# A change to a kernel

A Trainium2 kernel in raw Bass for eight cores. Each change is traced through the code before it is run; then its result is given, and at the end why.

## The inputs

From the reference program:

~~~python
D_MODEL = 1024
BATCH = 8
SEQ = 4096
DEPTH = 1
DEC_BATCH = 32
DEC_SEQ = 32
PAST_LEN = 2048
CHUNK = 64
N_PAST_CHUNKS = 8
N_BAND = N_PAST_CHUNKS + 1
D_CONV = D_MODEL // 2
D_ATT = D_MODEL - D_CONV
HEAD_DIM = 64
N_HEADS = D_ATT // HEAD_DIM
CONV_W = 3
REL_CLIP = 128
N_REL = 2 * REL_CLIP + 1
D_PLE = 256
EPS = 1e-6
SPLITS = (D_CONV, D_CONV, D_CONV, D_CONV, D_ATT, D_ATT, D_ATT, D_ATT)
D_IN = sum(SPLITS)
def setup_inputs(seed: int = 0) -> dict:
    key = jax.random.key(seed)
    ks = jax.random.split(key, 20)
    kv_win = min(N_PAST_CHUNKS * CHUNK, PAST_LEN)
    f32 = jnp.float32
    nrm = lambda k, shape, s: jax.random.normal(k, shape, f32) * s
    return {
        "x_prompt": nrm(ks[0], (BATCH, SEQ, D_MODEL), 1.0),
        "x_sample": nrm(ks[1], (DEC_BATCH, DEC_SEQ, D_MODEL), 1.0),
        "cache_k": nrm(ks[2], (DEPTH, DEC_BATCH, kv_win, N_HEADS, HEAD_DIM), 1.0),
        "cache_v": nrm(ks[3], (DEPTH, DEC_BATCH, kv_win, N_HEADS, HEAD_DIM), 1.0),
        "state_conv": nrm(ks[4], (DEPTH, DEC_BATCH, CONV_W - 1, D_CONV), 1.0),
        "p_prompt": nrm(ks[5], (DEPTH, BATCH, SEQ, D_PLE), 1.0),
        "p_sample": nrm(ks[6], (DEPTH, DEC_BATCH, DEC_SEQ, D_PLE), 1.0),
        "norm_in": 1.0 + nrm(ks[7], (DEPTH, D_MODEL), 0.02),
        "w_in": nrm(ks[8], (DEPTH, D_MODEL, D_IN), D_MODEL ** -0.5),
        "conv_w": nrm(ks[9], (DEPTH, CONV_W, D_CONV), CONV_W ** -0.5),
        "rel_bias": nrm(ks[10], (DEPTH, N_HEADS, N_REL), 0.5),
        "norm_conv": 1.0 + nrm(ks[11], (DEPTH, D_CONV), 0.02),
        "norm_att": 1.0 + nrm(ks[12], (DEPTH, D_ATT), 0.02),
        "w_out": nrm(ks[13], (DEPTH, D_CONV + D_ATT, D_MODEL), (D_CONV + D_ATT) ** -0.5),
        "ple_norm": 1.0 + nrm(ks[14], (DEPTH, D_MODEL), 0.02),
        "w_ple_gate": nrm(ks[15], (DEPTH, D_MODEL, D_MODEL), D_MODEL ** -0.5),
        "w_ple_proj": nrm(ks[16], (DEPTH, D_PLE, D_MODEL), D_PLE ** -0.5),
        "final_norm": 1.0 + nrm(ks[17], (D_MODEL,), 0.02),
    }
~~~

## The kernel

This version passes the check below. Parts that the changes do not touch are left out, as marked.

~~~python
import numpy as np
from contextlib import ExitStack
import concourse.bass as bass
import concourse.mybir as mybir
from concourse.bass_utils import run_bass_kernel_spmd
F32 = mybir.dt.float32
BF16 = mybir.dt.bfloat16
AF = mybir.ActivationFunctionType
ALU = mybir.AluOpType
D = 1024
NT = 33
SAMPLE = 0
EPS = 1e-6
N_CORES = 8
MASK = -1.0e30
RING = 6
XS = 5
NW = 50
KINDS = ("q", "k", "v", "a", "h", "c", "b", "z")
COL = {"h": 0, "b": 512, "c": 1024, "z": 1536, "q": 2048, "k": 2560, "v": 3072, "a": 3584}
W_IN = {"q": 8, "k": 8, "v": 16, "a": 16, "h": 24, "b": 24, "c": 32, "z": 32}
class Engine:
    def __init__(self, e):
        self.e, self.passed = e, {}
    def wait_ge(self, sem, n):
# ... lines 26 to 94 stand in the diff
def keys_to(n):
    return 544 if n == SAMPLE else 640
def slot_of(n):
    return 1 if n == SAMPLE else (n - 1) % RING
def key_pieces(n):
    out = []
    for b in range(keys_from(n) // 128, 5):
        r = ((n - 5 + b) % RING) * 128
        if out and out[-1][0] + out[-1][1] == 128 * b and out[-1][2] + out[-1][1] == r and 128 * b != 512:
            out[-1][1] += 128
        else:
            out.append([128 * b, 128, r])
# ... lines 107 to 114 stand in the diff
    do = lambda n, s: nc.dram_tensor(n, s, F32, kind="ExternalOutput").ap()
    xa = di("xa", [NT * 128, 1024]); pa = di("pa", [NT, 128, 256])
    ck = di("ck", [4, 128, 2048]); cv = di("cv", [4, 128, 2048])
    w_in = di("w_in", [1024, 4096]); w_out = di("w_out", [1024, 1024]); w_g = di("w_g", [1024, 1024]); w_p = di("w_p", [256, 1024])
    small = di("small", [128, 332]); rel = di("rel", [128, 2048]); final_norm = di("final_norm", [1024])
    ya_ = do("ya", [NT * 128, 1024]); ko = do("ko", [5, 128, 512]); vo = do("vo", [5, 128, 512])
    cp = do("cp", [128, 8]); csn = do("csn", [128, 32])
    es = ExitStack()
    with es:
        sbt = lambda n, s, d: es.enter_context(nc.sbuf_tensor(n, s, d))
        Win = sbt("Win", [128, 8, 4096], BF16)
        Wout = sbt("Wout", [128, 8, 1024], BF16)
# ... lines 127 to 132 left out
        KT = sbt("KT", [128, 4, RING * 128], BF16)
        V = sbt("V", [128, RING, 512], BF16)
        VN = sbt("VN", [32, 4, 512], BF16)
# ... lines 136 to 142 stand in the diff
        x1b = sbt("x1b", [128, 1024], BF16)
        xs1T = sbt("xs1T", [128, 2, 8, 128], BF16)
        Pe = sbt("Pe", [128, 2, 2, 640], BF16)
        PT = sbt("PT", [128, 2, 2, 5, 128], BF16)
# ... lines 147 to 153 stand in the diff
        sqc = sbt("sqc", [128, 512], BF16)
        sqa = sbt("sqa", [128, 512], BF16)
        kvst = sbt("kvst", [128, 512], F32)
# ... lines 157 to 174 stand in the diff
        s_small, s_tab, s_tab2, s_gf, s_cst, s_mask, s_g32, s_gf32 = (sem("i_" + n) for n in ("small", "tab", "tab2", "gf", "cst", "mask", "g32", "gf32"))
        s_wst = [sem(f"w_st{i}") for i in range(7)]
        s_wact, s_wdve = sem("w_act"), sem("w_dve")
        s_x = [sem(f"x_{i}") for i in range(XS)]
        s_sqx, s_rx0, s_rx, s_scx, s_xT = (sem("x_" + n) for n in ("sq", "r0", "r", "sc", "T"))
# ... lines 180 to 195 stand in the diff
        weights = []
        for c0 in (2048, 3072, 0, 1024):
            weights += [(w_in[d * 128:(d + 1) * 128, c0:c0 + 1024], Win[:, d, c0:c0 + 1024], "q" if c0 == 2048 else "in", d) for d in range(8)]
# ... lines 199 to 214 left out
        def bank_of(unit):
            return banks[TURN_NO[unit] % 3]
        def wait_turn(unit):
            i = TURN_NO[unit] - 3
            if i < 0:
                return
            what, n, j = TURNS[i]
            if what == "P":
                PE.wait_ge({"q": s_q, "k": s_k, "v": s_v, "a": s_a, "h": s_h, "c": s_u, "b": s_b, "z": s_z}[j], n + 1)
                if j == "k" and keeps(n):
                    PE.wait_ge(s_kf, kv_index(n) + 1)
                if j == "v" and keeps(n):
                    PE.wait_ge(s_vf, kv_index(n) + 1)
# ... lines 228 to 234 stand in the diff
                if n == 0:
# ... lines 236 to 244 stand in the diff
                        for d in range(8):
                            i = T_.matmul(bank[:, 128 * j:128 * j + 128], lhsT=Win[:, d, f:f + 128], rhs=X[:, d, :], start=(d == 0), stop=(d == 7), skip_group_check=True)
                i.then_inc(s_P[k], 1)
            def scores(n, j):
                PE.wait_ge(s_q, n + 1)
                PE.wait_ge(s_k, n + 1)
                PE.wait_ge(s_exp, 2 * (4 * n + j))
# ... lines 252 to 265 left out
                else:
# ... lines 267 to 271 left out
                    for e in range(2):
                        if n >= 5:
                            T_.matmul(scores_ps[:, e, 0:64], lhsT=ident[:], rhs=M0[:], start=False, stop=False, skip_group_check=True)
                        for T in (Thi, Tlo):
                            if n >= 2:
                                T_.matmul(scores_ps[:, e, 384:512], lhsT=ident[:], rhs=T[:, 2 * j + e, 0:128], start=False, stop=(T is Tlo), skip_group_check=True)
                            i = T_.matmul(scores_ps[:, e, 512:640], lhsT=ident[:], rhs=T[:, 2 * j + e, 128:256], start=False, stop=(T is Tlo), skip_group_check=True)
                i.then_inc(s_S, 1)
# ... lines 280 to 330 stand in the diff
                if n == 0:
                    wait_weights(PE, NW)
                PE.wait_ge(s_mT, 16 * (n + 1))
# ... lines 334 to 336 left out
            def embed(n, h):
                wait_turn(("p", n, h))
                bank = bank_of(("p", n, h))
# ... lines 340 to 343 left out
            PE.wait_ge(s_cst, 1)
            for what, n, j in PE_ORDER:
                if what == "P":
                    project(n, j)
                elif what == "S":
                    scores(n, j)
                elif what == "V":
# ... lines 351 to 360 stand in the diff
                    embed(n, j)
        def act_program():
            def cast(i):
# ... lines 364 to 366 left out
                if gain == "p":
                    S_.mul(out=dst, in_=place, mul=0.5).then_inc(s_wact, 1)
# ... lines 369 to 392 left out
            def keys(n):
                ACT.wait_ge(s_P["k"], n + 1)
                ACT.wait_ge(s_S, 4 * (n - 1))
                bank = bank_of(("P", n, "k"))
# ... lines 397 to 410 left out
            def copy_h(n):
                ACT.wait_ge(s_P["h"], n + 1)
                ACT.wait_ge(s_yc, n)
                S_.copy(out=ev[:, (3 * n + 1) % 2, :], in_=bank_of(("P", n, "h"))[:]).then_inc(s_h, 1)
            def tanh_z(n):
                ACT.wait_ge(s_P["z"], n + 1)
                ACT.wait_ge(s_a, n + 1)
                S_.activation(out=ev[:, (3 * n + 2) % 2, :], in_=bank_of(("P", n, "z"))[:], func=AF.Tanh, scale=0.5).then_inc(s_tz, 1)
            def square_conv(n):
                ACT.wait_ge(s_yc, n + 1)
# ... lines 421 to 439 stand in the diff
                ACT.wait_ge(s_rm, n + 1)
                ACT.wait_ge(s_sqm, n + 1)
                S_.activation(out=x1b[:], in_=xr[:, n % XS, :], func=AF.Copy, scale=st[:, n % 2, 3:4]).then_inc(s_scm, 1)
            def tanh_g(n, h):
                ACT.wait_ge(s_g, 2 * n + h + 1)
                ACT.wait_ge(s_gx, 2 * n + h)
                S_.activation(out=gt[:], in_=bank_of(("g", n, h))[:], func=AF.Tanh, scale=0.5).then_inc(s_gt, 1)
# ... lines 447 to 483 left out
        def dve_program():
# ... lines 485 to 500 left out
            def bias_table():
# ... lines 502 to 505 left out
                DVE.wait_ge(s_tab2, 1)
                V_.tensor_copy(out=Thi[:], in_=rst[:]).then_inc(s_tab2, 1)
                DVE.wait_ge(s_tab2, 2)
                V_.tensor_tensor(out=Tlo[:], in0=rst[:], in1=Thi[:], op=ALU.subtract).then_inc(s_tab2, 1)
            def values(n):
                DVE.wait_ge(s_P["v"], n + 1)
                DVE.wait_ge(s_PV, 4 * (n - 1))
# ... lines 513 to 519 stand in the diff
                DVE.wait_ge(s_h, n + 1)
                DVE.wait_ge(s_taps, n - 1)
                DVE.wait_ge(s_hist, n)
                bank, h = bank_of(("P", n, "c")), ev[:, (3 * n + 1) % 2, :]
                if n == SAMPLE:
                    view = lambda a: a.rearrange("p (j s t) -> p j s t", s=4, t=32)
                    for s in range(4):
                        i = V_.tensor_tensor(out=u[:, 0, :, 34 * s + 2:34 * s + 34], in0=view(bank[:])[:, :, s, :], in1=view(h)[:, :, s, :], op=ALU.mult)
                    i.then_inc(s_u, 1)
# ... lines 529 to 534 stand in the diff
                V_.tensor_tensor(out=ca[:], in0=bank_of(("P", n, "b"))[:], in1=ca[:], op=ALU.mult).then_inc(s_b, 1)
            def silu_z(n):
                z = ev[:, (3 * n + 2) % 2, :]
                DVE.wait_ge(s_tz, n + 1)
# ... lines 539 to 587 stand in the diff
            V_.memset(su[:], 1.0)
# ... lines 589 to 595 stand in the diff
            for what, n, j in DVE_ORDER:
                if what == "W":
                    cast(n)
                elif what == "tab":
                    bias_table()
                elif what == "v":
                    values(n)
                elif what == "a":
# ... lines 604 to 681 stand in the diff
                G_.memset(Tlo[0:64, :, 192:256], 0.0)
                G_.memset(M0[0:64, :], 0.0).then_inc(s_mask, 1)
                POOL.wait_ge(s_mask, 1)
                G_.memset(M0[64:128, :], MASK).then_inc(s_mask, 1)
                POOL.wait_ge(s_mask, 2)
            def final_gain():
                POOL.wait_ge(s_gf, 16)
# ... lines 689 to 695 left out
            def cache_values(j):
                POOL.wait_ge(s_PV, j)
                G_.dma_start(out=V[:, 2:6, :], in_=cv[j].rearrange("p (s t) -> p s t", t=512)).then_inc(s_cv, 16)
            POOL.wait_ge(s_cst, 2)
            cache_keys(0)
            cache_values(0)
            POOL.wait_ge(s_small, 16)
            for t in range(2):
                G_.tensor_copy(out=u[:, 0].rearrange("p j (s t) -> p j s t", t=34)[:, :, :, t], in_=scu[:, :, :, t])
# ... lines 705 to 722 stand in the diff
                    mask()
                elif what == "gf":
                    final_gain()
# ... lines 726 to 729 left out
        def sp_program():
            def load_weight(i):
                k, place = stage(i)
                for b in range(i - 1, -1, -1):
                    if STAGES[b] == k:
                        SP.wait_ge(s_wact if b % 2 == 0 else s_wdve, b // 2 + 1)
                        break
                Y_.dma_start(out=place, in_=weights[i][0]).then_inc(s_wst[k], 16)
            def load_x(n):
# ... lines 739 to 745 stand in the diff
                SP.wait_ge(s_P["z"], n - 1)
                Y_.dma_start_transpose(out=xsT[:, n % 2], in_=xsb[:]).then_inc(s_xT, 16)
# ... lines 748 to 756 stand in the diff
                if n < 2:
                    wait_weights(SP, NW)
# ... lines 759 to 765 stand in the diff
            def store_values(n):
                SP.wait_ge(s_vf, kv_index(n) + 1)
                Y_.dma_start(out=vo[kv_index(n)], in_=kvst[:]).then_inc(s_vo, 16)
            def store_conv(n):
                SP.wait_ge(s_cso, 1 if n == SAMPLE else 2)
                if n == SAMPLE:
                    Y_.dma_start(out=csn, in_=cso[:]).then_inc(s_co, 16)
# ... lines 773 to 779 left out
            for what, n, j in SP_ORDER:
                if what == "W":
                    load_weight(n)
                    if n == 7:
                        Y_.dma_start(out=rst[:].rearrange("p h x -> p (h x)"), in_=rel).then_inc(s_tab, 16)
                    if n == 23:
                        Y_.dma_start(out=gf[:], in_=bass.AP(final_norm.tensor, 0, [[0, 128], [1, 1024]])).then_inc(s_gf, 16)
                elif what == "x":
                    load_x(n)
                elif what == "Tx":
# ... lines 790 to 795 stand in the diff
                    store_y(n)
                elif what == "ko":
                    store_keys(n)
                elif what == "vo":
                    store_values(n)
                elif what == "co":
                    store_conv(n)
# ... lines 803 to 809 stand in the diff
        sp_program()
        pool_program()
        pe_program()
# ... lines 813 to 816 left out
def kernel(x_prompt, x_sample, cache_k, cache_v, state_conv, p_prompt, p_sample, norm_in, w_in, conv_w, rel_bias,
# ... lines 818 to 830 left out
    taps = f(conv_w)[0].reshape(3, 4, 128).transpose(2, 1, 0).reshape(128, 12)
# ... lines 832 to 846 left out
    R = res.results
# ... lines 848 to 850 left out
    ko = [R[c]["ko"].reshape(5, 128, 4, 128).transpose(0, 3, 2, 1).reshape(5, 128, 512) for c in range(N_CORES)]
    vo = [R[c]["vo"].reshape(5, 128, 512) for c in range(N_CORES)]
# ... lines 853 to 859 left out
~~~

## The check

Each version is built for the chip and then run in the instruction-level simulator with its race detector on. The run must end, and the outputs must be finite and agree with the reference within bounds. A version can fail by a data race, a semaphore race, a deadlock, NaN or inf, wrong values, a read of memory that it has not written, or a refusal by the build. The simulator fills memory that was never written with NaN and refuses most reads of bytes that still belong to an earlier tile. The race detector takes semaphore waits and drains, with what follows from them, as order. Queue order serves between TensorE's matmuls and transposes, except in the row-tile case below; on another engine it does not order a compute instruction's write after an earlier compute instruction's read, whatever the distance. It also counts as data races, when nothing orders them, two engines on one PSUM bank and 32-partition quadrant, reads included; two matmuls from different row tiles of one tiling mode into one bank and quadrant; and two Pool instructions in which different Q7 cores both read or both write the same 16 partitions, the cores being counted from each operand's start partition. A wait on an engine's compute instruction covers its earlier compute instructions. Most reads of SBUF or PSUM bytes last written under another tensor's name are refused, padding included.

## Change 1, to the kernel above

~~~diff
--- before.py
+++ after.py
@@ -26,69 +26,82 @@
         if n > 0 and self.passed.get(sem.name, 0) < n:
             self.passed[sem.name] = n
             self.e.wait_ge(sem, n)
-def at(n, slot):
-    return 8 * n + slot
+LENGTH = {"P": 1.8, "S": 0.7, "V": 0.6, "st": 0.1, "wo": 1.8, "g": 1.8, "p": 0.45}
 def score_slot(j):
     return 3.5 + 2 * j
-def weight_slot(i):
-    return (-2.5, 1.2, 3.3, 4.3)[i // 8] + 0.02 * (i % 8) if i < 32 else 5 + 12 * (i - 32) / 18
 def pe_order():
     out = []
     for n in range(NT):
-        out += [(at(n, s), "P", n, k) for s, k in enumerate(KINDS)]
+        out += [(8 * n + s, "P", n, k) for s, k in enumerate(KINDS)]
         for j in range(4):
-            out.append((at(n, score_slot(j)), "S", n, j))
-            out.append((at(n, score_slot(j) + 3.1), "V", n, j))
-        out.append((at(n, 13.7), "st", n, 0))
+            out.append((8 * n + score_slot(j), "S", n, j))
+            out.append((8 * n + score_slot(j) + 2.7, "V", n, j))
+        out.append((8 * n + 10.9, "st", n, 0))
         for h in range(2):
-            out.append((at(n, 14.1 + h), "wc", n, h))
-            out.append((at(n, 14.2 + h), "wa", n, h))
-            out.append((at(n, 18.2 + h), "g", n, h))
-            out.append((at(n, 18.3 + h), "p", n, h))
-    return [u[1:] for u in sorted(out, key=lambda u: u[0])]
+            out.append((8 * n + 14.6 + h, "wo", n, h))
+            out.append((8 * n + 18.7 + h, "g", n, h))
+            out.append((8 * n + 18.8 + h, "p", n, h))
+    return sorted(out, key=lambda u: u[0])
+SLOT = 3.5
+END, PE_ORDER, _t = {}, [], 0.0
+for _slot, *_u in pe_order():
+    _t = max(_t, SLOT * _slot) + LENGTH[_u[0]]
+    PE_ORDER.append(tuple(_u))
+    END[tuple(_u)] = _t
+def first(n):
+    return END["P", n, "q"] - LENGTH["P"]
+def weight_time(i):
+    begin = lambda u: END[u] - LENGTH[u[0]]
+    if i < 32:
+        return begin(("P", 0, "qvhc"[i // 8])) - 0.4 + 0.02 * (i % 8)
+    lo, hi, k, m = (END["P", 0, "z"], begin(("wo", 0, 0)), i - 32, 8) if i < 40 else (begin(("wo", 0, 0)), END["wo", 0, 1] + 3.0, i - 40, 10)
+    return lo + (hi - 0.5 - lo) * k / m
 def act_order():
-    out = [(weight_slot(i), "W", i, 0) for i in range(0, NW, 2)]
+    out = [(weight_time(i), "W", i, 0) for i in range(0, NW, 2)]
     for n in range(NT):
-        out += [(at(n, -5), "sqx", n, 0), (at(n, -4.2), "scx", n, 0)]
-        out += [(at(n, 0.9), "q", n, 0), (at(n, 1.9), "k", n, 0), (at(n, 2.95), "vf", n, 0), (at(n, 3.9), "a", n, 0),
-                (at(n, 4.9), "h", n, 0), (at(n, 7.9), "z", n, 0), (at(n, 8.6), "sqc", n, 0), (at(n, 13.3), "sqa", n, 0)]
-        out += [(at(n, score_slot(h // 2) + 0.5 + 0.3 * (h % 2)), "e", n, h) for h in range(8)]
-        out += [(at(n, 15.9), "sqm", n, 0), (at(n, 16.5), "scm", n, 0), (at(n, 19.0), "t", n, 0), (at(n, 20.0), "t", n, 1), (at(n, 21.0), "sqf", n, 0)]
+        t = first(n)
+        out += [(t - 17, "sqx", n, 0), (t - 14, "scx", n, 0)]
+        out += [(END["P", n, k], k, n, 0) for k in ("q", "k", "a", "h", "z")]
+        out += [(END["P", n, "v"] + 0.8, "vf", n, 0), (END["P", n, "z"] + 3.5, "sqc", n, 0)]
+        out += [(END["S", n, h // 2] + 1.5 + 0.8 * (h % 2), "e", n, h) for h in range(8)]
+        out += [(END["V", n, 3] + 1.3, "sqa", n, 0), (END["wo", n, 1] + 1.0, "sqm", n, 0), (END["wo", n, 1] + 3.0, "scm", n, 0)]
+        out += [(END["g", n, h], "t", n, h) for h in range(2)]
+        out += [(END["p", n, 1] + 2.5, "sqf", n, 0)]
     return [u[1:] for u in sorted(out, key=lambda u: u[0])]
 def dve_order():
-    out = [(weight_slot(i), "W", i, 0) for i in range(1, NW, 2)] + [(1.15, "tab", 0, 0)]
+    out = [(weight_time(i), "W", i, 0) for i in range(1, NW, 2)] + [(0.0, "tab", 0, 0)]
     for n in range(NT):
-        out += [(at(n, 2.9), "v", n, 0), (at(n, 4.0), "a", n, 0), (at(n, 5.9), "u", n, 0), (at(n, 6.95), "b", n, 0), (at(n, 8.0), "z", n, 0)]
-        out += [(at(n, score_slot(h // 2) + 0.25 + 0.3 * (h % 2)), "m", n, h) for h in range(8)]
-        out += [(at(n, score_slot(j) + 1.1), "nm", n, j) for j in range(4)]
-        out += [(at(n, 13.1), "ya", n, 0), (at(n, 14.0), "rd", n, 0)]
-        for h in range(2):
-            out += [(at(n, 14.6 + h), "m1", n, h), (at(n, 14.8 + h), "m2", n, h), (at(n, 19.4 + h), "gm", n, h)]
+        out += [(END["P", n, "v"], "v", n, 0), (END["P", n, "a"] + 0.7, "a", n, 0), (END["P", n, "c"], "u", n, 0), (END["P", n, "b"] + 0.1, "b", n, 0), (END["P", n, "z"] + 0.7, "z", n, 0)]
+        out += [(END["S", n, h // 2] + 0.8 * (h % 2), "m", n, h) for h in range(8)]
+        out += [(END["st", n, 0], "rd", n, 0), (END["V", n, 3], "y", n, 0), (END["V", n, 3] + 2.8, "ys", n, 0)]
+        out += [(END["wo", n, h], "m1", n, h) for h in range(2)] + [(END["p", n, h] + 0.1, "gm", n, h) for h in range(2)]
+        out += [(END["p", n, 1] + 4.5, "fin", n, 0)]
     return [u[1:] for u in sorted(out, key=lambda u: u[0])]
 def pool_order():
-    out = []
+    out = [(0.1, "mask", 0, 0), (20.0, "gf", 0, 0)]
     for n in range(NT):
-        out += [(at(n, -4.6), "rx", n, 0), (at(n, 6.0), "taps", n, 0), (at(n, 14.05), "rr", n, 0), (at(n, 16.2), "rm", n, 0),
-                (at(n, 19.6), "gx", n, 0), (at(n, 20.6), "gx", n, 1), (at(n, 21.3), "rf", n, 0), (at(n, 21.4), "fin", n, 0), (at(n, 10), "pT", n, 0)]
-    out += [(at(0, 3.4), "mask", 0, 0), (at(0, 9.0), "gf", 0, 0)]
-    out += [(at(SAMPLE, score_slot(j) + 0.3), "ck", SAMPLE, j + 1) for j in range(3)]
-    out += [(at(SAMPLE, score_slot(j) + 3.3), "cv", SAMPLE, j + 1) for j in range(3)]
+        out += [(first(n) - 15.5, "rx", n, 0), (END["P", n, "c"] + 0.8, "hist", n, 0), (END["V", n, 3] + 2.0, "rr", n, 0), (END["wo", n, 1] + 2.2, "rm", n, 0),
+                (END["p", n, 0] + 0.9, "gx", n, 0), (END["p", n, 1] + 0.9, "gx", n, 1), (END["p", n, 1] + 3.7, "rf", n, 0), (first(n) + 20, "pT", n, 0)]
+    out += [(END["S", SAMPLE, j] + 0.3, "ck", SAMPLE, j + 1) for j in range(3)]
+    out += [(END["V", SAMPLE, j] + 0.3, "cv", SAMPLE, j + 1) for j in range(3)]
     return [u[1:] for u in sorted(out, key=lambda u: u[0])]
 def sp_order():
     before = lambda i: i - 6 if i < 42 else i - 3 if i >= 45 else 41
-    out = [(weight_slot(before(i)) + 0.01 if i >= 6 else -9, "W", i, 0) for i in range(NW)]
+    out = [(weight_time(before(i)) + 0.01 if i >= 6 else -40, "W", i, 0) for i in range(NW)]
     for n in range(NT):
-        out += [(at(n, -8.0), "x", n, 0), (at(n, -3.9), "Tx", n, 0), (at(n, 16.8), "Tm", n, 0), (at(n, 22.0), "y", n, 0)]
-        out += [(at(n, score_slot(h // 2) + 1.4 + 0.1 * (h % 2)), "TP", n, h) for h in range(8)]
-        if n == SAMPLE or n >= NT - 4:
-            out += [(at(n, 2.2), "ko", n, 0), (at(n, 3.2), "vo", n, 0)]
+        out += [(first(n) - 27 if n != 3 else END["wo", 0, 1] + 3.2, "x", n, 0), (first(n) - 12.5, "Tx", n, 0), (END["V", n, 3] + 3.3, "Ty", n, 0), (END["wo", n, 1] + 4.2, "Tm", n, 0), (END["p", n, 1] + 6.0, "y", n, 0)]
+        out += [(END["S", n, h // 2] + 2.4 + 0.8 * (h % 2), "TP", n, h) for h in range(8)]
+        if keeps(n):
+            out += [(END["P", n, "k"] + 0.7, "ko", n, 0), (END["P", n, "v"] + 1.5, "vo", n, 0)]
         if n == SAMPLE or n == NT - 1:
-            out.append((at(n, 8.0), "co", n, 0))
+            out.append((END["P", n, "c"] + 1.0, "co", n, 0))
         if n == SAMPLE:
-            out.append((at(n, 3.3), "vn", n, 0))
+            out.append((END["P", n, "v"] + 0.7, "vn", n, 0))
     return [u[1:] for u in sorted(out, key=lambda u: u[0])]
-PE_ORDER, ACT_ORDER, DVE_ORDER, POOL_ORDER, SP_ORDER = pe_order(), act_order(), dve_order(), pool_order(), sp_order()
-TURNS = [u for u in PE_ORDER if u[0] in ("P", "st", "wc", "wa", "g", "p")]
+def keeps(n):
+    return n == SAMPLE or n >= NT - 4
+ACT_ORDER, DVE_ORDER, POOL_ORDER, SP_ORDER = act_order(), dve_order(), pool_order(), sp_order()
+TURNS = [u for u in PE_ORDER if u[0] in ("P", "st", "wo", "g", "p")]
 TURN_NO = {u: i for i, u in enumerate(TURNS)}
 def keys_from(n):
     return 128 * max(0, 5 - n) if n != SAMPLE else 0
@@ -107,8 +120,6 @@
     return out
 def kv_index(n):
     return 0 if n == SAMPLE else 1 + n - (NT - 4)
-def keeps(n):
-    return n == SAMPLE or n >= NT - 4
 def build_program():
     nc = bass.Bass("TRN2", target_bir_lowering=False, dynamic_dma_scratch_size=4096)
     di = lambda n, s: nc.dram_tensor(n, s, F32, kind="ExternalInput").ap()
@@ -136,7 +147,9 @@
         QT = sbt("QT", [128, 2, 4, 128], BF16)
         zas = sbt("zas", [128, 2, 512], BF16)
         yc = sbt("yc", [128, 2, 512], BF16)
-        ya = sbt("yaT", [128, 2, 512], BF16)
+        yaT = sbt("yaT", [128, 2, 4, 128], BF16)
+        y32 = sbt("y32", [128, 512], F32)
+        yb = sbt("yb", [128, 512], BF16)
         xsT = sbt("xsT", [128, 2, 8, 128], BF16)
         xr = sbt("xr", [128, XS, 1024], F32)
         xsb = sbt("xsb", [128, 1024], BF16)
@@ -147,7 +160,6 @@
         ev = sbt("ev", [128, 2, 512], F32)
         u = sbt("u", [128, 2, 4, 136], F32)
         ca = sbt("ca", [128, 512], F32)
-        tb = sbt("tb", [128, 512], F32)
         gt = sbt("gt", [128, 512], F32)
         pT = sbt("pT", [128, 2, 2, 128], BF16)
         gf = sbt("gf", [128, 1024], F32)
@@ -157,18 +169,18 @@
         sml = sbt("sml", [128, 332], F32)
         ident = sbt("ident", [128, 128], BF16)
         pick = sbt("pick", [128, 128], BF16)
-        g32 = sbt("g32", [128, 16], F32)
+        g32 = sbt("g32", [128, 24], F32)
         gq = sbt("gq", [128, 8], F32)
         cso = sbt("cso", [128, 32], F32)
-        st = sbt("st", [128, 2, 8], F32)
+        st = sbt("st", [128, 2, 12], F32)
         nm = sbt("nm", [128, 2, 8], F32)
         su = sbt("su", [128, 2, 8], F32)
         ones = sbt("ones", [128, 8], BF16)
-        cst = sbt("cst", [128, 4], F32)
+        cst = sbt("cst", [128, 8], F32)
         scores_ps = es.enter_context(nc.psum_tensor("scores", [128, 2, 1024], F32))
         pv_ps = es.enter_context(nc.psum_tensor("pv", [128, 512], F32))
         banks = [es.enter_context(nc.psum_tensor(f"bk{i}", [128, 512], F32)) for i in range(3)]
-        gin, gy, gple = g32[:, 0:8], sml[:, 8:16], g32[:, 8:16]
+        gin, gy, gple = g32[:, 0:8], g32[:, 16:24], g32[:, 8:16]
         cw = sml[:, 24:36].rearrange("p (j t) -> p j t", t=3)
         scu = sml[:, 36:68].rearrange("p (j s t) -> p j s t", s=4, t=2)
         sem = lambda n: es.enter_context(nc.semaphore(n))
@@ -180,16 +192,16 @@
         s_P = {k: sem("P_" + k) for k in KINDS}
         s_q, s_k, s_kf, s_v, s_vf, s_ta, s_a, s_h, s_u, s_b, s_tz, s_z, s_yc, s_sqc = (
             sem("e_" + n) for n in ("q", "k", "kf", "v", "vf", "ta", "a", "h", "u", "b", "tz", "z", "yc", "sqc"))
-        s_hist, s_t0, s_t1, s_t2, s_t3, s_taps, s_cso = (sem("t_" + n) for n in ("hist", "0", "1", "2", "3", "taps", "cso"))
-        s_S, s_ttr, s_exp, s_rc, s_nm, s_PV, s_ya, s_sqa = (sem("a_" + n) for n in ("S", "ttr", "exp", "rc", "nm", "PV", "ya", "sqa"))
+        s_hist, s_t0, s_t1, s_taps, s_cso = (sem("t_" + n) for n in ("hist", "0", "1", "taps", "cso"))
+        s_S, s_max, s_exp, s_rc, s_PV, s_y32, s_sqa, s_ys, s_yT = (sem("a_" + n) for n in ("S", "max", "exp", "rc", "PV", "y32", "sqa", "ys", "yT"))
         s_PT = [sem(f"a_PT{i}") for i in range(2)]
         s_ck, s_cv, s_vn = sem("c_k"), sem("c_v"), sem("c_vn")
-        s_st, s_rd, s_rr, s_wc, s_wa, s_m1, s_m2 = (sem("m_" + n) for n in ("st", "rd", "rr", "wc", "wa", "m1", "m2"))
+        s_st, s_rd, s_ra0, s_rr, s_wo, s_m1 = (sem("m_" + n) for n in ("st", "rd", "ra0", "rr", "wo", "m1"))
         s_sqm, s_rm0, s_rm, s_scm, s_mT = (sem("m_" + n) for n in ("sq", "r0", "r", "sc", "T"))
         s_g, s_p, s_gt, s_gm, s_gx = (sem("g_" + n) for n in ("g", "p", "gt", "gm", "gx"))
         s_pT = [sem(f"g_pT{i}") for i in range(2)]
-        s_sqf, s_rf0, s_rf, s_f1, s_fin = (sem("f_" + n) for n in ("sq", "r0", "r", "1", "fin"))
-        s_y = [sem(f"y_{i}") for i in range(XS)]
+        s_sqf, s_rf0, s_rf, s_fin = (sem("f_" + n) for n in ("sq", "r0", "r", "fin"))
+        s_out = [sem(f"y_{i}") for i in range(XS)]
         s_ko, s_vo, s_co = sem("o_k"), sem("o_v"), sem("o_c")
         PE, ACT, DVE, POOL, SP = (Engine(x) for x in (nc.tensor, nc.scalar, nc.vector, nc.gpsimd, nc.sync))
         T_, S_, V_, G_, Y_ = nc.tensor, nc.scalar, nc.vector, nc.gpsimd, nc.sync
@@ -228,7 +240,7 @@
             elif what == "st":
                 PE.wait_ge(s_rd, n + 1)
             else:
-                PE.wait_ge({"wc": s_m1, "wa": s_m2, "g": s_gt, "p": s_gm}[what], 2 * n + j + 1)
+                PE.wait_ge({"wo": s_m1, "g": s_gt, "p": s_gm}[what], 2 * n + j + 1)
         def pe_program():
             def project(n, k):
                 wait_turn(("P", n, k))
@@ -236,9 +248,10 @@
                     wait_weights(PE, W_IN[k])
                 PE.wait_ge(s_xT, 16 * (n + 1))
                 bank, X = bank_of(("P", n, k)), xsT[:, n % 2]
-                if k == "v":
+                if k in ("v", "a"):
+                    f = COL[k]
                     for d in range(8):
-                        i = T_.matmul(bank[:], lhsT=X[:, d, :], rhs=Win[:, d, 3072:3584], start=(d == 0), stop=(d == 7))
+                        i = T_.matmul(bank[:], lhsT=X[:, d, :], rhs=Win[:, d, f:f + 512], start=(d == 0), stop=(d == 7))
                 else:
                     for j in range(4):
                         f = COL[k] + 128 * j
@@ -280,51 +293,45 @@
             def products(n, j):
                 PE.wait_ge(s_PT[j % 2], 32 * ((4 * n + j) // 2 + 1))
                 PE.wait_ge(s_v, n + 1)
-                PE.wait_ge(s_ya, n)
+                PE.wait_ge(s_y32, n)
                 if n == SAMPLE:
                     PE.wait_ge(s_cv, 16 * (j + 1))
                     PE.wait_ge(s_vn, 64)
-                    for s in range(4):
-                        out = lambda e: pv_ps[64 * e:64 * e + 64, 128 * j + 32 * s:128 * j + 32 * s + 32]
+                for e in range(2):
+                    c = 128 * j + 64 * e
+                    if n == SAMPLE:
                         for t in range(4):
-                            for e in range(2):
-                                T_.matmul(out(e), lhsT=V[:, 2 + s, 128 * t + 64 * e:128 * t + 64 * e + 64], rhs=PT[:, j % 2, e, t, 32 * s:32 * s + 32],
-                                          start=(t == 0), stop=False, skip_group_check=True)
-                        for e in range(2):
-                            i = T_.matmul(out(e), lhsT=VN[0:32, s, 128 * j + 64 * e:128 * j + 64 * e + 64], rhs=PT[0:32, j % 2, e, 4, 32 * s:32 * s + 32],
-                                          start=False, stop=True, skip_group_check=True, tile_position=(0, 64 * e))
-                else:
-                    b0 = keys_from(n) // 128
-                    for b in range(b0, 5):
-                        for e in range(2):
-                            i = T_.matmul(pv_ps[64 * e:64 * e + 64, 128 * j:128 * j + 128], lhsT=V[:, (n - 5 + b) % RING, 128 * j + 64 * e:128 * j + 64 * e + 64],
-                                          rhs=PT[:, j % 2, e, b, :], start=(b == b0), stop=(b == 4), skip_group_check=True)
+                            for s in range(4):
+                                T_.matmul(pv_ps[32 * s:32 * s + 32, c:c + 64], lhsT=PT[:, j % 2, e, t, 32 * s:32 * s + 32], rhs=V[:, 2 + s, 128 * t + 64 * e:128 * t + 64 * e + 64],
+                                          start=(t == 0), stop=False, skip_group_check=True, tile_position=(0, 32 * s))
+                        for s in range(4):
+                            i = T_.matmul(pv_ps[32 * s:32 * s + 32, c:c + 64], lhsT=PT[0:32, j % 2, e, 4, 32 * s:32 * s + 32], rhs=VN[0:32, s, c:c + 64],
+                                          start=False, stop=True, skip_group_check=True, tile_position=(0, 32 * s))
+                    else:
+                        b0 = keys_from(n) // 128
+                        for b in range(b0, 5):
+                            i = T_.matmul(pv_ps[:, c:c + 64], lhsT=PT[:, j % 2, e, b, :], rhs=V[:, (n - 5 + b) % RING, c:c + 64],
+                                          start=(b == b0), stop=(b == 4), skip_group_check=True)
                 i.then_inc(s_PV, 1)
             def statistics(n):
                 wait_turn(("st", n, 0))
                 bank = bank_of(("st", n, 0))
                 PE.wait_ge(s_sqc, n + 1)
-                PE.wait_ge(s_sqa, n + 1)
-                for c, sq in ((0, sqc), (1, sqa)):
-                    for j in range(4):
-                        i = T_.matmul(bank[:, c:c + 1], lhsT=sq[:, 128 * j:128 * j + 128], rhs=ones[:, 0:1], start=(j == 0), stop=(j == 3), skip_group_check=True)
+                for j in range(4):
+                    i = T_.matmul(bank[:, 0:1], lhsT=sqc[:, 128 * j:128 * j + 128], rhs=ones[:, 0:1], start=(j == 0), stop=(j == 3), skip_group_check=True)
                 i.then_inc(s_st, 1)
-            def out_conv(n, h):
-                wait_turn(("wc", n, h))
-                bank = bank_of(("wc", n, h))
+            def out_project(n, h):
+                wait_turn(("wo", n, h))
+                bank = bank_of(("wo", n, h))
                 if n == 0:
                     wait_weights(PE, 40)
                 PE.wait_ge(s_yc, n + 1)
                 for j in range(4):
-                    i = T_.matmul(bank[:], lhsT=yc[:, n % 2, 128 * j:128 * j + 128], rhs=Wout[:, j, 512 * h:512 * h + 512], start=(j == 0), stop=(j == 3))
-                i.then_inc(s_wc, 1)
-            def out_att(n, h):
-                wait_turn(("wa", n, h))
-                bank = bank_of(("wa", n, h))
-                PE.wait_ge(s_ya, n + 1)
+                    T_.matmul(bank[:], lhsT=yc[:, n % 2, 128 * j:128 * j + 128], rhs=Wout[:, j, 512 * h:512 * h + 512], start=(j == 0), stop=False)
+                PE.wait_ge(s_yT, 16 * (n + 1))
                 for j in range(4):
-                    i = T_.matmul(bank[:], lhsT=ya[:, n % 2, 128 * j:128 * j + 128], rhs=Wout[:, 4 + j, 512 * h:512 * h + 512], start=(j == 0), stop=(j == 3))
-                i.then_inc(s_wa, 1)
+                    i = T_.matmul(bank[:], lhsT=yaT[:, n % 2, j, :], rhs=Wout[:, 4 + j, 512 * h:512 * h + 512], start=False, stop=(j == 3))
+                i.then_inc(s_wo, 1)
             def gate(n, h):
                 wait_turn(("g", n, h))
                 bank = bank_of(("g", n, h))
@@ -351,10 +358,8 @@
                     products(n, j)
                 elif what == "st":
                     statistics(n)
-                elif what == "wc":
-                    out_conv(n, j)
-                elif what == "wa":
-                    out_att(n, j)
+                elif what == "wo":
+                    out_project(n, j)
                 elif what == "g":
                     gate(n, j)
                 else:
@@ -421,19 +426,18 @@
                 ACT.wait_ge(s_st, n)
                 S_.activation(out=sqc[:], in_=yc[:, n % 2, :], func=AF.Square).then_inc(s_sqc, 1)
             def square_att(n):
-                ACT.wait_ge(s_ya, n + 1)
-                ACT.wait_ge(s_st, n)
-                S_.activation(out=sqa[:], in_=ya[:, n % 2, :], func=AF.Square).then_inc(s_sqa, 1)
+                ACT.wait_ge(s_y32, n + 1)
+                S_.activation(out=sqa[:], in_=y32[:], func=AF.Square, accum_out=st[:, n % 2, 8:9]).then_inc(s_sqa, 1)
             def exponential(n, h):
                 j, e = h // 2, h % 2
                 lo, hi = keys_from(n), keys_to(n)
-                ACT.wait_ge(s_ttr, 8 * n + h + 1)
+                ACT.wait_ge(s_max, 8 * n + h + 1)
                 ACT.wait_ge(s_PT[j % 2], 32 * ((4 * n + j) // 2))
                 ACT.wait_ge(s_cst, 2)
                 S_.activation(out=Pe[:, j % 2, e, lo:hi], in_=scores_ps[:, e, lo:hi], func=AF.Exp, bias=nm[:, n % 2, h:h + 1],
                               accum_out=su[:, n % 2, h:h + 1]).then_inc(s_exp, 1)
             def square_m(n):
-                ACT.wait_ge(s_m2, 2 * n + 2)
+                ACT.wait_ge(s_m1, 2 * n + 2)
                 ACT.wait_ge(s_mT, 16 * n)
                 S_.activation(out=x1b[:], in_=xr[:, n % XS, :], func=AF.Square, accum_out=st[:, n % 2, 2:3]).then_inc(s_sqm, 1)
             def scale_m(n):
@@ -513,7 +517,7 @@
                 V_.tensor_copy(out=V[:, slot_of(n), :], in_=bank_of(("P", n, "v"))[:]).then_inc(s_v, 1)
             def silu_a(n):
                 DVE.wait_ge(s_ta, n + 1)
-                DVE.wait_ge(s_ya, n - 1)
+                DVE.wait_ge(s_y32, n - 1)
                 V_.scalar_tensor_tensor(out=zas[:, n % 2, :], in0=ev[:, (3 * n) % 2, :], scalar=1.0, in1=bank_of(("P", n, "a"))[:], op0=ALU.add, op1=ALU.mult).then_inc(s_a, 1)
             def conv_in(n):
                 DVE.wait_ge(s_P["c"], n + 1)
@@ -529,6 +533,27 @@
                 else:
                     view = lambda a: a.rearrange("p (j t) -> p j t", t=128)
                     V_.tensor_tensor(out=u[:, n % 2, :, 2:130], in0=view(bank[:]), in1=view(h), op=ALU.mult).then_inc(s_u, 1)
+            def taps(n):
+                if n == SAMPLE:
+                    w = u[:, 0].rearrange("p j (s t) -> p j s t", t=34)
+                    tap = lambda j, k: w[:, j, :, k:k + 32]
+                    out = lambda j: ca[:, 128 * j:128 * j + 128].rearrange("p (s t) -> p s t", t=32)
+                else:
+                    tap = lambda j, k: u[:, n % 2, j, k:k + 128]
+                    out = lambda j: ca[:, 128 * j:128 * j + 128]
+                DVE.wait_ge(s_u, n + 1)
+                DVE.wait_ge(s_yc, n)
+                for j in range(4):
+                    i = V_.tensor_scalar(out=out(j), in0=tap(j, 0), scalar1=cw[:, j, 0:1], scalar2=None, op0=ALU.mult)
+                i.then_inc(s_t0, 1)
+                DVE.wait_ge(s_t0, n + 1)
+                for j in range(4):
+                    i = V_.scalar_tensor_tensor(out=out(j), in0=tap(j, 1), scalar=cw[:, j, 1:2], in1=out(j), op0=ALU.mult, op1=ALU.add)
+                i.then_inc(s_t1, 1)
+                DVE.wait_ge(s_t1, n + 1)
+                for j in range(4):
+                    i = V_.scalar_tensor_tensor(out=out(j), in0=tap(j, 2), scalar=cw[:, j, 2:3], in1=out(j), op0=ALU.mult, op1=ALU.add)
+                i.then_inc(s_taps, 1)
             def conv_gate(n):
                 DVE.wait_ge(s_P["b"], n + 1)
                 DVE.wait_ge(s_taps, n + 1)
@@ -539,49 +564,56 @@
                 V_.scalar_tensor_tensor(out=z, in0=z, scalar=1.0, in1=bank_of(("P", n, "z"))[:], op0=ALU.add, op1=ALU.mult).then_inc(s_z, 1)
                 DVE.wait_ge(s_z, n + 1)
                 DVE.wait_ge(s_b, n + 1)
-                DVE.wait_ge(s_wc, 2 * (n - 1))
+                DVE.wait_ge(s_wo, 2 * (n - 1))
                 DVE.wait_ge(s_sqc, n - 1)
                 V_.tensor_tensor(out=yc[:, n % 2, :], in0=z, in1=ca[:], op=ALU.mult).then_inc(s_yc, 1)
             def row_max(n, h):
                 j, e = h // 2, h % 2
                 DVE.wait_ge(s_S, 4 * n + j + 1)
                 DVE.wait_ge(s_exp, 8 * n + h - 16)
-                V_.tensor_reduce(out=nm[:, n % 2, h:h + 1], in_=scores_ps[:, e, keys_from(n):keys_to(n)], axis=mybir.AxisListType.X, op=ALU.max, negate=True).then_inc(s_ttr, 1)
-            def normalise(n, j):
-                lo, hi = keys_from(n), keys_to(n)
-                DVE.wait_ge(s_exp, 8 * n + 2 * j + 2)
-                V_.reciprocal(out=su[:, n % 2, 2 * j:2 * j + 2], in_=su[:, n % 2, 2 * j:2 * j + 2]).then_inc(s_rc, 1)
-                DVE.wait_ge(s_rc, 4 * n + j + 1)
-                for e in range(2):
-                    P = Pe[:, j % 2, e, lo:hi]
-                    V_.tensor_scalar(out=P, in0=P, scalar1=su[:, n % 2, 2 * j + e:2 * j + e + 1], scalar2=None, op0=ALU.mult).then_inc(s_nm, 1)
-            def gated_att(n):
+                V_.tensor_reduce(out=nm[:, n % 2, h:h + 1], in_=scores_ps[:, e, keys_from(n):keys_to(n)], axis=mybir.AxisListType.X, op=ALU.max, negate=True).then_inc(s_max, 1)
+            def attention_out(n):
+                DVE.wait_ge(s_exp, 8 * n + 8)
+                V_.reciprocal(out=su[:, n % 2, :], in_=su[:, n % 2, :]).then_inc(s_rc, 1)
                 DVE.wait_ge(s_PV, 4 * n + 4)
                 DVE.wait_ge(s_a, n + 1)
-                DVE.wait_ge(s_wa, 2 * (n - 1))
-                DVE.wait_ge(s_sqa, n - 1)
-                V_.tensor_tensor(out=ya[:, n % 2, :], in0=pv_ps[:], in1=zas[:, n % 2, :], op=ALU.mult).then_inc(s_ya, 1)
-            def statistics(n):
+                DVE.wait_ge(s_rc, n + 1)
+                DVE.wait_ge(s_ys, n)
+                DVE.wait_ge(s_sqa, n)
+                for h in range(8):
+                    c = slice(64 * h, 64 * h + 64)
+                    i = V_.scalar_tensor_tensor(out=y32[:, c], in0=pv_ps[:, c], scalar=su[:, n % 2, h:h + 1], in1=zas[:, n % 2, c], op0=ALU.mult, op1=ALU.mult)
+                i.then_inc(s_y32, 1)
+            def conv_statistics(n):
                 DVE.wait_ge(s_st, n + 1)
-                V_.tensor_scalar(out=st[:, n % 2, 6:8], in0=bank_of(("st", n, 0))[:, 0:2], scalar1=float(2048 * EPS), scalar2=float(1.0 / 512.0), op0=ALU.add, op1=ALU.mult).then_inc(s_rd, 1)
-            def add_conv(n, h):
+                DVE.wait_ge(s_m1, 2 * (n - 1))
+                V_.tensor_scalar(out=st[:, n % 2, 6:8], in0=bank_of(("st", n, 0))[:, 0:1].to_broadcast([128, 2]), scalar1=float(2048 * EPS), scalar2=None, op0=ALU.add).then_inc(s_rd, 1)
+            def scale_att(n):
+                DVE.wait_ge(s_rr, n + 1)
+                DVE.wait_ge(s_yT, 16 * n)
+                V_.tensor_scalar(out=yb[:], in0=y32[:], scalar1=st[:, n % 2, 8:9], scalar2=st[:, n % 2, 7:8], op0=ALU.mult, op1=ALU.mult).then_inc(s_ys, 1)
+            def add_out(n, h):
                 X = xr[:, n % XS, 512 * h:512 * h + 512]
-                DVE.wait_ge(s_wc, 2 * n + h + 1)
+                DVE.wait_ge(s_wo, 2 * n + h + 1)
                 DVE.wait_ge(s_rr, n + 1)
                 DVE.wait_ge(s_scx, n + 1)
-                V_.scalar_tensor_tensor(out=X, in0=bank_of(("wc", n, h))[:], scalar=st[:, n % 2, 6:7], in1=X, op0=ALU.mult, op1=ALU.add).then_inc(s_m1, 1)
-            def add_att(n, h):
-                X = xr[:, n % XS, 512 * h:512 * h + 512]
-                DVE.wait_ge(s_wa, 2 * n + h + 1)
-                DVE.wait_ge(s_m1, 2 * n + h + 1)
-                V_.scalar_tensor_tensor(out=X, in0=bank_of(("wa", n, h))[:], scalar=st[:, n % 2, 7:8], in1=X, op0=ALU.mult, op1=ALU.add).then_inc(s_m2, 1)
+                V_.scalar_tensor_tensor(out=X, in0=bank_of(("wo", n, h))[:], scalar=st[:, n % 2, 6:7], in1=X, op0=ALU.mult, op1=ALU.add).then_inc(s_m1, 1)
+            def final(n):
+                X = xr[:, n % XS, :]
+                DVE.wait_ge(s_rf, n + 1)
+                DVE.wait_ge(s_gx, 2 * n + 2)
+                DVE.wait_ge(s_gf32, 1)
+                V_.scalar_tensor_tensor(out=X, in0=X, scalar=st[:, n % 2, 5:6], in1=gf[:], op0=ALU.mult, op1=ALU.mult).then_inc(s_fin, 1)
             def gated_embed(n, h):
                 DVE.wait_ge(s_p, 2 * n + h + 1)
                 DVE.wait_ge(s_gt, 2 * n + h + 1)
                 V_.scalar_tensor_tensor(out=gt[:], in0=gt[:], scalar=1.0, in1=bank_of(("p", n, h))[:], op0=ALU.add, op1=ALU.mult).then_inc(s_gm, 1)
             V_.memset(ones[:], 1.0)
             V_.memset(cst[:, 0:2], float(D * EPS))
-            V_.memset(cst[:, 2:4], -0.5)
+            V_.memset(cst[:, 2:3], -0.5)
+            V_.memset(cst[:, 3:4], 0.5)
+            V_.memset(cst[:, 4:5], -0.5)
+            V_.memset(cst[:, 5:6], float(2048 * EPS))
             V_.memset(u[:], 0.0).then_inc(s_cst, 1)
             V_.memset(st[:], 0.0)
             V_.memset(nm[:], 0.0)
@@ -589,7 +621,8 @@
             V_.memset(Pe[:], 0.0).then_inc(s_cst, 1)
             DVE.wait_ge(s_small, 16)
             V_.tensor_scalar(out=g32[:, 0:8], in0=sml[:, 0:8], scalar1=32.0, scalar2=None, op0=ALU.mult)
-            V_.tensor_scalar(out=g32[:, 8:16], in0=sml[:, 16:24], scalar1=32.0, scalar2=None, op0=ALU.mult).then_inc(s_g32, 1)
+            V_.tensor_scalar(out=g32[:, 8:16], in0=sml[:, 16:24], scalar1=32.0, scalar2=None, op0=ALU.mult)
+            V_.tensor_scalar(out=g32[:, 16:24], in0=sml[:, 8:16], scalar1=float(512.0 ** 0.5), scalar2=None, op0=ALU.mult).then_inc(s_g32, 1)
             V_.tensor_scalar(out=gq[:], in0=sml[:, 0:8], scalar1=4.0, scalar2=None, op0=ALU.mult).then_inc(s_g32, 1)
             V_.tensor_copy(out=ident[:], in_=sml[:, 68:196])
             V_.tensor_copy(out=pick[:], in_=sml[:, 196:324]).then_inc(s_g32, 1)
@@ -604,78 +637,55 @@
                     silu_a(n)
                 elif what == "u":
                     conv_in(n)
+                    taps(n)
                 elif what == "b":
                     conv_gate(n)
                 elif what == "z":
                     silu_z(n)
                 elif what == "m":
                     row_max(n, j)
-                elif what == "nm":
-                    normalise(n, j)
-                elif what == "ya":
-                    gated_att(n)
                 elif what == "rd":
-                    statistics(n)
+                    conv_statistics(n)
+                elif what == "y":
+                    attention_out(n)
+                elif what == "ys":
+                    scale_att(n)
                 elif what == "m1":
-                    add_conv(n, j)
-                elif what == "m2":
-                    add_att(n, j)
-                else:
+                    add_out(n, j)
+                elif what == "gm":
                     gated_embed(n, j)
+                else:
+                    final(n)
         def pool_program():
             def rsqrt(n, c, done, half, full):
                 POOL.wait_ge(done, n + 1)
                 G_.tensor_tensor(out=st[:, n % 2, c + 1:c + 2], in0=st[:, n % 2, c:c + 1], in1=cst[:, 0:1], op=ALU.add).then_inc(half, 1)
                 POOL.wait_ge(half, n + 1)
                 G_.tensor_tensor(out=st[:, n % 2, c + 1:c + 2], in0=st[:, n % 2, c + 1:c + 2], in1=cst[:, 2:3], op=ALU.pow).then_inc(full, 1)
-            def rsqrt_pair(n):
+            def rsqrt_branches(n):
+                c = st[:, n % 2, 8:9]
+                POOL.wait_ge(s_sqa, n + 1)
+                G_.tensor_tensor(out=c, in0=c, in1=cst[:, 5:6], op=ALU.add).then_inc(s_ra0, 1)
+                POOL.wait_ge(s_ra0, n + 1)
                 POOL.wait_ge(s_rd, n + 1)
-                G_.tensor_tensor(out=st[:, n % 2, 6:8], in0=st[:, n % 2, 6:8], in1=cst[:, 2:4], op=ALU.pow).then_inc(s_rr, 1)
-            def taps(n):
+                G_.tensor_tensor(out=st[:, n % 2, 6:9], in0=st[:, n % 2, 6:9], in1=cst[:, 2:5], op=ALU.pow).then_inc(s_rr, 1)
+            def history(n):
+                POOL.wait_ge(s_u, n + 1)
                 if n == SAMPLE:
-                    w = u[:, 0].rearrange("p j (s t) -> p j s t", t=34)
-                    tap = lambda j, k: w[:, j, :, k:k + 32]
-                    out = lambda a, j: a[:, 128 * j:128 * j + 128].rearrange("p (s t) -> p s t", t=32)
-                else:
-                    tap = lambda j, k: u[:, n % 2, j, k:k + 128]
-                    out = lambda a, j: a[:, 128 * j:128 * j + 128]
-                POOL.wait_ge(s_u, n + 1)
-                POOL.wait_ge(s_yc, n)
-                for j in range(4):
-                    G_.tensor_scalar(out=out(ca, j), in0=tap(j, 0), scalar1=cw[:, j, 0:1], scalar2=None, op0=ALU.mult)
-                for j in range(4):
-                    i = G_.tensor_scalar(out=out(tb, j), in0=tap(j, 1), scalar1=cw[:, j, 1:2], scalar2=None, op0=ALU.mult)
-                i.then_inc(s_t0, 1)
-                POOL.wait_ge(s_t0, n + 1)
-                G_.tensor_tensor(out=ca[:], in0=ca[:], in1=tb[:], op=ALU.add).then_inc(s_t1, 1)
-                POOL.wait_ge(s_t1, n + 1)
-                for j in range(4):
-                    i = G_.tensor_scalar(out=out(tb, j), in0=tap(j, 2), scalar1=cw[:, j, 2:3], scalar2=None, op0=ALU.mult)
-                i.then_inc(s_t2, 1)
-                if n == SAMPLE:
-                    G_.tensor_copy(out=cso[:].rearrange("p (j s t) -> p j s t", s=4, t=2), in_=w[:, :, :, 32:34]).then_inc(s_cso, 1)
+                    G_.tensor_copy(out=cso[:].rearrange("p (j s t) -> p j s t", s=4, t=2), in_=u[:, 0].rearrange("p j (s t) -> p j s t", t=34)[:, :, :, 32:34]).then_inc(s_cso, 1)
                     POOL.wait_ge(s_cso, 1)
                     G_.memset(u[:, 1, :, 0:2], 0.0).then_inc(s_hist, 1)
                 elif n < NT - 1:
+                    POOL.wait_ge(s_taps, n)
                     G_.tensor_copy(out=u[:, (n + 1) % 2, :, 0:2], in_=u[:, n % 2, :, 128:130]).then_inc(s_hist, 1)
                 else:
                     POOL.wait_ge(s_co, 16)
                     G_.tensor_copy(out=cso[:, 0:8].rearrange("p (j t) -> p j t", t=2), in_=u[:, n % 2, :, 128:130]).then_inc(s_cso, 1)
-                POOL.wait_ge(s_t2, n + 1)
-                G_.tensor_tensor(out=ca[:], in0=ca[:], in1=tb[:], op=ALU.add).then_inc(s_taps, 1)
             def add_embed(n, h):
                 X = xr[:, n % XS, 512 * h:512 * h + 512]
                 POOL.wait_ge(s_gm, 2 * n + h + 1)
                 POOL.wait_ge(s_scm, n + 1)
                 G_.tensor_tensor(out=X, in0=X, in1=gt[:], op=ALU.add).then_inc(s_gx, 1)
-            def final(n):
-                X = xr[:, n % XS, :]
-                POOL.wait_ge(s_rf, n + 1)
-                POOL.wait_ge(s_gx, 2 * n + 2)
-                G_.tensor_scalar(out=X, in0=X, scalar1=st[:, n % 2, 5:6], scalar2=None, op0=ALU.mult).then_inc(s_f1, 1)
-                POOL.wait_ge(s_f1, n + 1)
-                POOL.wait_ge(s_gf32, 1)
-                G_.tensor_tensor(out=X, in0=X, in1=gf[:], op=ALU.mult).then_inc(s_fin, 1)
             def mask():
                 POOL.wait_ge(s_tab2, 3)
                 G_.memset(Thi[0:64, :, 192:256], MASK)
@@ -705,18 +715,16 @@
             for what, n, j in POOL_ORDER:
                 if what == "rx":
                     rsqrt(n, 0, s_sqx, s_rx0, s_rx)
-                elif what == "taps":
-                    taps(n)
+                elif what == "hist":
+                    history(n)
                 elif what == "rr":
-                    rsqrt_pair(n)
+                    rsqrt_branches(n)
                 elif what == "rm":
                     rsqrt(n, 2, s_sqm, s_rm0, s_rm)
                 elif what == "gx":
                     add_embed(n, j)
                 elif what == "rf":
                     rsqrt(n, 4, s_sqf, s_rf0, s_rf)
-                elif what == "fin":
-                    final(n)
                 elif what == "pT":
                     load_p(n)
                 elif what == "mask":
@@ -739,7 +747,7 @@
                 k = n % XS
                 if n == 3 or n == 4:
                     wait_weights(SP, NW)
-                SP.wait_ge(s_y[k], 16 * (n // XS))
+                SP.wait_ge(s_out[k], 16 * (n // XS))
                 Y_.dma_start(out=xr[:, k, :], in_=xa[128 * n:128 * n + 128, :]).then_inc(s_x[k], 16)
             def transpose_x(n):
                 SP.wait_ge(s_scx, n + 1)
@@ -748,9 +756,13 @@
             def transpose_P(n, h):
                 j, e = h // 2, h % 2
                 lo = keys_from(n)
-                SP.wait_ge(s_nm, 8 * n + h + 1)
+                SP.wait_ge(s_exp, 8 * n + h + 1)
                 SP.wait_ge(s_PV, 4 * n + j - 1)
                 Y_.dma_start_transpose(out=PT[:, j % 2, e, lo // 128:5, :], in_=Pe[:, j % 2, e, lo:640]).then_inc(s_PT[j % 2], 16)
+            def transpose_y(n):
+                SP.wait_ge(s_ys, n + 1)
+                SP.wait_ge(s_wo, 2 * (n - 1))
+                Y_.dma_start_transpose(out=yaT[:, n % 2], in_=yb[:]).then_inc(s_yT, 16)
             def transpose_m(n):
                 SP.wait_ge(s_scm, n + 1)
                 SP.wait_ge(s_g, 2 * (n - 1))
@@ -759,7 +771,7 @@
                 Y_.dma_start_transpose(out=xs1T[:, n % 2], in_=x1b[:]).then_inc(s_mT, 16)
             def store_y(n):
                 SP.wait_ge(s_fin, n + 1)
-                Y_.dma_start(out=ya_[128 * n:128 * n + 128, :], in_=xr[:, n % XS, :]).then_inc(s_y[n % XS], 16)
+                Y_.dma_start(out=ya_[128 * n:128 * n + 128, :], in_=xr[:, n % XS, :]).then_inc(s_out[n % XS], 16)
             def store_keys(n):
                 SP.wait_ge(s_kf, kv_index(n) + 1)
                 Y_.dma_start(out=ko[kv_index(n)], in_=kvst[:]).then_inc(s_ko, 16)
@@ -790,6 +802,8 @@
                     transpose_x(n)
                 elif what == "TP":
                     transpose_P(n, j)
+                elif what == "Ty":
+                    transpose_y(n)
                 elif what == "Tm":
                     transpose_m(n)
                 elif what == "y":
@@ -803,7 +817,7 @@
                 else:
                     move_values()
             for k in range(XS):
-                SP.wait_ge(s_y[k], 16 * len(range(k, NT, XS)))
+                SP.wait_ge(s_out[k], 16 * len(range(k, NT, XS)))
             SP.wait_ge(s_ko, 16 * 5)
             SP.wait_ge(s_vo, 16 * 5)
             SP.wait_ge(s_co, 32)
~~~

### Trace

1. The diff in order.
 - Schedule: `END` times replace slots; units `wc`/`wa` become `wo`, `st` moves to slot 10.9, V to +2.7; all five orders are rebuilt.
 - Tensors: `ya` becomes `yaT`, `y32` and `yb` added, `tb` gone; `g32` 24, `st` 12, `cst` 8 columns; `gy` is `g32[:, 16:24]`.
 - Semaphores: `s_max`, `s_y32`, `s_ys`, `s_yT`, `s_ra0`, `s_wo`, `s_out` in; the `nm`, `wc`, `wa`, `m2` chains out.
 - PE: `a` is token-major; PV is token-major; `st` has one column; `out_project` is one 8-matmul group.
 - ACT: `square_att` reads `y32` and accumulates into `st` column 8.
 - DVE: gains `taps`, `attention_out`, `scale_att`, `final`; loses `normalise`.
 - Pool: `history`, `rsqrt_branches`.
 - SP: `transpose_P` waits `s_exp`; `transpose_y` is new.

2. Order and deadlock. One tile is 28 time units and PE work is 14.4+2.8+2.4+0.1+3.6+3.6+0.9 = 27.8, so the lag settles. The steady order of bank turns is q, k, v, g0(n-2), p0(n-2), st(n-1), a, g1, p1, h, c, b, wo0(n-1), z, wo1(n-1). Each turn waits for the consumer three back: g0 on `s_q`, p0 on `s_k`, st on `s_v`, a on `s_gt`, p1 on `s_rd`, h on `s_a`, wo0 on `s_h`, wo1 on `s_b`. Each consumer is placed at or soon after its unit's END, before the waiting unit. No reverse edge appears.

3. Can the y chain close before `wo`? y stands at END V3, sqa +1.3, rr +2.0, ys +2.8, Ty +3.3. V3 ends near 28n+46.95, so Ty is near 50.25. wo0 ends at 52.9 or later, so anything on DVE, ACT, Pool or SP that needs wo0 is queued after the chain. The tail p, gm +0.1, gx +0.9, sqf +2.5, rf +3.7, fin +4.5, y +6.0 is monotone. The order holds.

4. Weights. `x` for n=3 waits all 50 casts and stands at END wo(0,1)+3.2; cast 49 stands before +2.5, and the SP load of 49 earlier still. Tm(0), also behind `wait_weights(SP, NW)`, is at +4.2. sqm(0) at +1.0 and m1(0,1) need nothing later on SP. The staging map and `load_p` bodies are left out; the printed lines show no cycle.

5. Do `taps` on DVE read history that Pool wrote unordered? For n=0 the columns come from `G_.tensor_copy(out=u[:, 0]...` with no increment, and `DVE.wait_ge(s_hist, n)` is wait 0. But Pool then runs `rx` for tile 0, whose `s_rx` feeds the scaling on ACT, then `s_scx`, `s_xT`, PE and `s_P["c"]`, which `conv_in(0)` awaits. A wait on an engine's compute instruction covers its earlier compute instructions, so the copies are ordered. For n=1 `s_hist` 1 covers the memset of `u[:, 1, :, 0:2]`. For n=2, `history(1)` writes `u[0]` columns 0:2 after `s_taps` 1, and `conv_in(2)` waits `s_hist` 2, so the `cso` read is over. For n=32 the `s_co` 16 wait guards `cso`.

6. `ca`: taps(n) wait `s_yc` n, which follows `silu_z(n-1)`'s read. The passes are separated by `s_t0` and `s_t1`; the four writes in a pass are disjoint. `conv_gate` waits `s_taps` n+1. `cw` lies in `sml`, and DVE has waited `s_small` 16.

7. Sample PV. For each e, t=0 starts four groups at partitions 0, 32, 64, 96. The Trainium skill's PSUM page says a start clears bits over the bank and the quadrants written, so the four do not disturb one another; within a quadrant e=0 finishes before e=1 starts, and finished data stays. All row positions are 0, so no second row tile writes a quadrant. K is 128, then 32 on `VN[0:32]` and `PT[0:32]`, equal bases. The skill allows column tiles at 32j, 96 included. The later tiles write 128 partitions.

8. Pe without normalising. `transpose_P(n,h)` waits `s_exp` 8n+h+1, the writer. The next exponential waits `s_PT[j%2]` for 32*((4n+j)//2): at n=1, j=1 that is 64, meaning both transposes of each of the two earlier odd j. All transposes stay on SP's stream. Columns 544:640 of the sample hold the DVE memset ordered by `s_cst` 2.

9. `su`: reciprocal waits `s_exp` 8n+8 and the reads wait `s_rc`. Could exponential(n+2) overwrite it early? It waits `s_max` from a row maximum queued on DVE two tiles later, so that wait covers the reads of tile n. Closed.

10. `y32`: attention_out waits `s_ys` n and `s_sqa` n, both old readers; products wait `s_y32` n before reusing `pv_ps`. `yb` waits `s_yT` 16n; `yaT` waits `s_wo` 2(n-1), its reader two tiles back. `zas` waits `s_y32` n-1. `sqa` is rewritten after the previous square, through the same chain.

11. `st` columns 6:9. conv_statistics(n) waits `s_m1` 2(n-1), which covers add_out(n-2) and the earlier DVE read of column 7. ACT's column 8 write follows `s_y32`, hence `s_ys`. Pool adds EPS, waits `s_ra0` and `s_rd`, then raises to -0.5, 0.5, -0.5 from `cst[:, 2:5]`, memset before the `s_cst` counts Pool waits for.

12. Values. With A and C the sums of squares plus 2048 EPS (both branches carry a factor 2, hence 4*512), `yb` is y * A^-0.5 * C^0.5, and `add_out` multiplies the whole bank by C^-0.5. Both halves come out normalised, with sqrt(512) in `gy`. Head h covers columns 64h, matching c = 128j+64e. The `a` bank is token-major like `zas`.

13. `gy` moved to `g32`, written before the first `s_g32` increment. The cast body is partly left out; Win casts with gains from the same `g32` precede the Wout casts on both engines.

14. Legality. `attention_out`, `add_out` and `silu_a` have one PSUM tensor each; Pool touches only SBUF; `yb`'s two scalars are both F32. PSUM stays at 4+1+3 banks. SBUF grows by about 1.1 KiB per partition (3072 new, 2048 freed, 80 in columns); the full total cannot be formed. `to_broadcast` on a [128,1] PSUM slice is a zero step read, which nothing printed forbids.

15. `final` on DVE waits `s_rf`, `s_gx` 2n+2 and `s_gf32`; `store_y` waits `s_fin`, and `load_x` waits `s_out[k]`.

16. Weighing: no fault was found. The riskiest new access is DVE's read of the sample history written by Pool without its own increment; the chain through `rx` to `DVE.wait_ge(s_P["c"], n + 1)` closes it. The residue is in omitted staging lines and SBUF space. The forecast is a pass.

Verdict before the run: it passes the check (chance of passing: 75 in 100).

### Result

The version passed the check.

## Why change 1 passed

A near version deadlocked:

~~~text
DeadlockException: Deadlock detected!
simulate(): machine quiescent with 5 timeline(s) still parked — deadlock:
  Core 0: PL waits for PE, PE waits for PL.
  Core 0: PL is stuck at I-1264 (EventSemaphore, just before kernel.py:701): a_S (Sem154) is 0 and must be >= 1. PE I-2281 (Matmult, kernel.py:274) would add 1, but comes 26 instructions after I-2255, where PE is stuck; 131 more instructions would add to it.
  Core 0: PE is stuck at I-2255 (EventSemaphore, just before kernel.py:269): i_mask (Sem105) is 0 and must be >= 2. PL I-1269 (Memset, kernel.py:689) would add 1, but comes 5 instructions after I-1264, where PL is stuck; 1 more instruction would add to it.
[cut]
~~~

From that version to this one (the hunks that bear on the fault; 2 others are left out):

~~~diff
--- before.py
+++ after.py
@@ -27,5 +27,4 @@
             self.passed[sem.name] = n
             self.e.wait_ge(sem, n)
-SLOT = 3.4
 LENGTH = {"P": 1.8, "S": 0.7, "V": 0.6, "st": 0.1, "wo": 1.8, "g": 1.8, "p": 0.45}
 def score_slot(j):
@@ -43,14 +42,19 @@
             out.append((8 * n + 18.7 + h, "g", n, h))
             out.append((8 * n + 18.8 + h, "p", n, h))
-    return [u[1:] for u in sorted(out, key=lambda u: u[0])]
-PE_ORDER = pe_order()
-END = {}
-_t = 0.0
-for _u in PE_ORDER:
-    END[_u] = _t = _t + LENGTH[_u[0]]
+    return sorted(out, key=lambda u: u[0])
+SLOT = 3.5
+END, PE_ORDER, _t = {}, [], 0.0
+for _slot, *_u in pe_order():
+    _t = max(_t, SLOT * _slot) + LENGTH[_u[0]]
+    PE_ORDER.append(tuple(_u))
+    END[tuple(_u)] = _t
 def first(n):
     return END["P", n, "q"] - LENGTH["P"]
 def weight_time(i):
-    return SLOT * ((-2.5, 1.2, 3.3, 4.3)[i // 8] + 0.02 * (i % 8) if i < 32 else 5 + 12 * (i - 32) / 18)
+    begin = lambda u: END[u] - LENGTH[u[0]]
+    if i < 32:
+        return begin(("P", 0, "qvhc"[i // 8])) - 0.4 + 0.02 * (i % 8)
+    lo, hi, k, m = (END["P", 0, "z"], begin(("wo", 0, 0)), i - 32, 8) if i < 40 else (begin(("wo", 0, 0)), END["wo", 0, 1] + 3.0, i - 40, 10)
+    return lo + (hi - 0.5 - lo) * k / m
 def act_order():
     out = [(weight_time(i), "W", i, 0) for i in range(0, NW, 2)]
@@ -75,5 +79,5 @@
     return [u[1:] for u in sorted(out, key=lambda u: u[0])]
 def pool_order():
-    out = [(3.3 * SLOT, "mask", 0, 0), (9 * SLOT, "gf", 0, 0)]
+    out = [(0.1, "mask", 0, 0), (20.0, "gf", 0, 0)]
     for n in range(NT):
         out += [(first(n) - 15.5, "rx", n, 0), (END["P", n, "c"] + 0.8, "hist", n, 0), (END["V", n, 3] + 2.0, "rr", n, 0), (END["wo", n, 1] + 2.2, "rm", n, 0),
~~~

The order of Pool's queue is what the near version broke. `scores` on PE needs the masks: the message stops PE ahead of the Matmult that would raise `a_S`, waiting for `i_mask` >= 2, which `mask()` supplies. Pool's "ck" entry waits for `a_S` >= 1, the first score unit. So "mask" must precede "ck" on Pool; the wait cycle in the message shows this.

The near version placed the mask at `(3.3 * SLOT, "mask", 0, 0)`, which is 3.3 × 3.4 = 11.22. Its END was a plain sum, `END[_u] = _t = _t + LENGTH[_u[0]]`, so S(0,0), after q, k, v and a, ended at 4 × 1.8 + 0.7 = 7.9. "ck" at +0.3 was 8.2, ahead of the mask. Pool stopped at the wait for `a_S` >= 1 with the mask's memset 5 instructions behind it, and PE stopped before the increment Pool needed.

Here `(0.1, "mask", 0, 0)` sorts right after "rx" of tile 0, and `_t = max(_t, SLOT * _slot) + LENGTH[_u[0]]` gives S(0,0) an END of 13.0 and "ck" 13.3. "tab" at 0.0 stands after DVE's casts 1, 3, 5 and 7 and feeds `POOL.wait_ge(s_tab2, 3)`. Before the change, slots 3.4 and 3.8 kept the same order. Either change alone would order the pair (not run).

On a chip. No chip run of this version is shown, and a pass in the simulator leaves that open.

The trace in hindsight. The forecast was right, but no step put "mask" against "ck", the order on which the near version deadlocked. Step 2's "No reverse edge appears" covers bank turns only; steps 3 and 4 argue the y chain, the tail and the weight loads. The conclusion about deadlock was therefore incomplete rather than false.

Step 3's "V3 ends near 28n+46.95" is false for n = 0 and n = 32: recounted, V(0,3) ends at 44.4, since no gate units run yet, and V(32,3) at 28n+43.8, since no projections follow; for a middle tile 46.95 is right. The chain still precedes wo(0,0), which ends at 53.2, and wo(32,0), which ends at 28n+52.9.

Recounts that hold: 27.8 of work in step 2, the waits three turns back, 64 in step 8, and 3072, 2048 and 80 bytes in step 14. Steps 4, 13 and 14 leaned on left-out lines; for steps 4 and 13 the pass settles those doubts for the simulator only.

To carry over. When queue orders are rebuilt from estimated times, check one-time set-up entries as well as the steady loop: on each in-order queue, an entry that unblocks another engine must sort ahead of any entry that waits for something that engine does only after it is unblocked.
